# A change to a kernel

A Trainium2 kernel in raw Bass. Each change is traced through the code before it is run; then its result is given, and at the end why.

## The inputs

From the reference program:

~~~python
D_MODEL = 1024
BATCH = 1
SEQ = 512
DEPTH = 1
HEAD_DIM = 128
HEADS_PER_GROUP = 4
ATTN_GROUPS = ((128, 1), (512, 4), (2048, 16))
N_ATTN_GROUPS = len(ATTN_GROUPS)
ATTN_HEADS = HEADS_PER_GROUP * N_ATTN_GROUPS
ATTN_QK_WIDTH = ATTN_HEADS * HEAD_DIM
ATTN_OUT_WIDTH = HEADS_PER_GROUP * HEAD_DIM
BLOCK = 128
ROPE_THETA = 500000.0
ROPE_DIM = HEAD_DIM // 4
SSM_WIDTH = 512
SSM_GROUP = 16
SSM_GROUPS = SSM_WIDTH // SSM_GROUP
SSM_STATE = 64
DT_MIN = 0.001
DT_MAX = 0.1
D_FF = -(-8 * D_MODEL // (3 * 256)) * 256
PLE_DIM = 256
EPS = 1e-6
IN_WIDTH = 3 * ATTN_QK_WIDTH + SSM_WIDTH + 2 * D_MODEL
D_RNN = 1280
RNN_BLOCK = 64
N_RNN_BLOCKS = D_RNN // RNN_BLOCK
CONV_WIDTH = 4
LRU_C = 8.0
N_HEADS_MLA = 16
QK_NOPE = 64
QK_ROPE = 32
V_HEAD = 64
Q_LORA = 384
KV_LORA = 256
ROPE_THETA_2 = 10000.0
Q_BLOCK = 128
D_FF_2 = 2816
FFN_CONV = 3
D_IN = D_RNN + Q_LORA + KV_LORA + QK_ROPE + 2 * D_MODEL
_drawn_inputs = setup_inputs
def setup_inputs(seed=0):
    out = dict(first_inputs(seed))
    for name, value in second_inputs(seed + 1).items():
        if name != "x":
            out[name + "_2"] = value
    return out
def setup_inputs(seed=0):
    import zlib
    import numpy as np
    out = dict(_drawn_inputs(seed))
    spreads = {}
    factors = {'g_mix': 4.196,
     'a_re': 64.0,
     'a_im': 3.316,
     'log_dt': 3.399,
     'b_re': 4.681,
     'b_im': 4.644,
     'c_re': 4.599,
     'c_im': 4.662,
     'b_ada_2': 3.9,
     'norm1_g_2': 8.0,
     'conv_b_2': 7.179,
     'b_gate_a_2': 64.0,
     'b_gate_x_2': 59.294,
     'q_norm_g_2': 8.0,
     'w_uq_2': 2.888,
     'kv_norm_g_2': 8.0,
     'norm2_g_2': 8.0,
     'ffn_conv_b_2': 34.467,
     'final_g_2': 7.57}
    for name, (base, spread) in spreads.items():
        noise = np.random.default_rng([zlib.crc32(name.encode()), seed]).standard_normal(out[name].shape)
        drawn = base * np.exp(spread * noise) if base else spread * noise
        out[name] = __import__('jax').numpy.asarray(drawn.astype(out[name].dtype))
    for name, factor in factors.items():
        out[name] = (out[name] * factor).astype(out[name].dtype)
    return out
~~~

## The kernel

This version passes the check below. Parts that the changes do not touch are left out, as marked.

~~~python
import math
from contextlib import ExitStack
import numpy as np
import concourse.bass as bass
from concourse import mybir
F32 = mybir.dt.float32
F32R = mybir.dt.float32r
BF16 = mybir.dt.bfloat16
I32 = mybir.dt.int32
ALU = mybir.AluOpType
ACT = mybir.ActivationFunctionType
AX = mybir.AxisListType.X
ADD, SUB, MUL, MAX, MIN = ALU.add, ALU.subtract, ALU.mult, ALU.max, ALU.min
T = 512
CB = 8
W = CB * 128
NRAW, NHL = 4, 3
# ... lines 18 to 54 left out
class Counts:
# ... lines 56 to 63 left out
    def sig(self, kind, *key, by=1):
        name = SHARED.get(kind, kind)
        n = self.total.get(name, 0) + by
        self.total[name] = n
        if (kind,) + key in self.value:
            raise ValueError(f"{kind} {key} twice")
        self.value[(kind,) + key] = n
        return self.sem(kind), by
    def at(self, kind, *key):
        if self.known is None:
            return self.sem(kind), 1
        return self.sem(kind), self.known[(kind,) + key]
# ... lines 76 to 84 left out
XG, RBS = [(22, 23), (24, 25), (26, 27), (28, 29), (67, 68), (69, 70), (71, 72), (73, 74)], 66
N1 = [(2 * k, 2 * k + 1) for k in range(8)]
# ... lines 87 to 90 left out
LOW, HIGH, BB, CCP, PP, BL, CP, TT, BT, U4 = 30, 31, 32, 33, 34, (35, 36), 37, 40, (41, 42), 43
ER, EI, RW, DEC, BREP = 44, 45, 46, 47, (75, 76)
GR, GI, W1, W2, W3, H1, H2, Y4 = 48, 49, 50, 26, 27, 28, 29, 27
QT, KT, VT, VN, PT_, PR = (51, 54), (52, 55), (53, 56), (57, 58), (61, 62), (59, 60)
O = [[63 + 4 * g + h for h in range(4)] for g in range(3)]
AT = [(O[1][h], O[2][h]) for h in range(4)]
RN, RW2, SW = 77, 78, (46, 79)
ROWS = ((20, 21, 78), (58, 51, 52))
# ... lines 99 to 106 left out
CR, WADA, PART, POS2 = 20, (22, 24, 26), 28, 29
# ... lines 108 to 113 left out
QL, KL = [(49, 50), (30, 31), (72, 73)], [(32, 33), (47, 48)]
# ... lines 115 to 119 left out
QM, KM, PM, PTM, RM = (70, 71), (75, 78), 34, ((24, 25, 26, 27), (28, 29, 39, 40)), (79, 74)
GR2 = [66, 65, 64, 63, 62, 70, 71, 75]
ACTS2 = [(42 + 2 * m, 43 + 2 * m) for m in range(11)]
XS = [(20, 21), (22, 23), (24, 25), (26, 27), (28, 29), (42, 43), (44, 45), (46, 47)]
# ... lines 124 to 130 stand in the diff
SHUF = list(range(16, 32)) + list(range(16))
def perm(ap, d):
    return ap if d == 1 else ap.rearrange("p (r l) -> p l r", r=d)
def nat(ap, d):
    return ap if d == 1 else ap.rearrange("p (l r) -> p l r", r=d)
def program(nc, blocks, wst, xT, pT, small, consts, pos1, pos2, cT, wadaT, bcmp, ccmp, gblk, spare, spare2, us, ys, shd, out):
    ctx = ExitStack()
    with ctx:
        def sb(name, shape, dt=F32):
            return ctx.enter_context(nc.sbuf_tensor(name, shape, dt))
        raw = sb("raw", [128, NRAW * W])
        whi = sb("whi", [128, NHL * W], F32R)
        wlo = sb("wlo", [128, NHL * W], F32R)
# ... lines 144 to 158 left out
        B = [ctx.enter_context(nc.psum_tensor(f"bank{i}", [128, 512], F32))[:, :] for i in range(8)]
        counts = Counts(nc, ctx)
        sig, at = counts.sig, counts.at
        def now(kind):
            return counts.sem(kind), counts.total[kind]
        def F(i, n=1):
            return tf[i] if n == 1 else wide[i]
        def R(i):
            return tr[i]
# ... lines 168 to 171 left out
        first, done = {}, {}
        def made(name, m):
            return at("blk", done[name, m])
        def chunk_at(name, m):
            return first.get((name, m), 0) // CB
        def on_pool(c):
            return first.get(("uq", 0), 10 ** 6) // CB <= c <= first.get(("pm", 2), 0) // CB
        def lo_at(c):
            return at("log" if on_pool(c) else "lov", c)
        M_PREV, M_DIAG, M_BLK, M_LAST, FAR = 0, 128, 256, 896, 3.0e38
        def score_parts(g, part):
# ... lines 183 to 188 stand in the diff
        def tensor(e):
            count = [0]
            def blk(name, k, m, bank, hi, lo, start, stop):
                n = count[0]
                count[0] += 1
                c = n // CB
                if n == 0:
                    e.wait_ge(*at("lo_a"))
                elif n % CB == 0 or n == 4:
                    e.wait_ge(*lo_at(c))
                blocks[n:n + 1] = [(name, k, m[1] if type(m) is tuple else m)]
                first.setdefault((name, m), n)
                done[name, m] = n
# ... lines 202 to 204 left out
                e.matmul(bank, wlo[:, o:o + 128], hi, start=False, stop=stop).then_inc(*sig("blk", n))
            def proj(name, m, bank, ops, ks=None, k0=0, need=None):
                for k in range(len(ops)) if ks is None else ks:
                    if need:
                        e.wait_ge(*at("oplo", need, k))
                    hi, lo = ops[k]
                    blk(name, k0 + k, m, bank, R(hi), R(lo), k == 0, k == len(ops) - 1)
            def proj2(a, ma, ba, b, mb, bb, ops, need, k0=0):
                for k in range(len(ops)):
                    proj(a, ma, ba, ops, [k], k0, need)
                    proj(b, mb, bb, ops, [k], k0)
            def total(name, acc, bank, last=7):
                e.wait_ge(*at("acc", name, last))
# ... lines 218 to 238 left out
            def turn(bank, tile, n, kind, *key):
                for c in range(n):
                    ins = e.transpose(bank[:, c * 128:(c + 1) * 128], F(tile)[:, c * 128:(c + 1) * 128], ident[:, :])
                ins.then_inc(*sig(kind, *key))
# ... lines 243 to 245 left out
            for k in range(8):
                e.wait_ge(*at("oplo", "xg", k))
                for j in range(4):
                    proj("in", 36 + j, B[4 + j], XG, [k])
                if k == 5:
# ... lines 251 to 261 stand in the diff
                bank = B[2 + part]
# ... lines 263 to 271 stand in the diff
                ins.then_inc(*sig("sc", b, part))
# ... lines 273 to 279 stand in the diff
                    elif n < 2:
                        src, keys = p0[:, n * 128:(2 * n + 1) * 128], [0] if n == 0 else [0, 1]
# ... lines 282 to 294 stand in the diff
                e.wait_ge(*at("cp", j))
# ... lines 296 to 301 stand in the diff
                        o = 640 * c + 160 * k
                        ins = e.matmul(B[7][:, k * 128:(k + 1) * 128], b0, F(CP, 3)[:, o:o + 128], start=c == 0, stop=c == 1)
                ins.then_inc(*sig("direct", j))
            def ssm_b(j):
                e.wait_ge(*at("bT", j, 1))
                e.wait_ge(*at("u4", j, 3))
                for c in range(2):
                    for k in range(4):
                        ks = slice(k * 128, (k + 1) * 128)
                        ins = e.matmul(B[5 + c][:, ks], F(BT[c])[:, ks], F(U4)[:, ks], start=True, stop=True)
                ins.then_inc(*sig("bu", j))
            def ssm_c(j):
                e.wait_ge(*at("T", j, 3))
                e.wait_ge(*at("state", j))
                for k in range(4):
                    ks, o = slice(k * 128, (k + 1) * 128), 160 * k + 32
                    e.matmul(B[7][:, ks], F(TT)[:, ks], F(U4)[:, ks], start=True, stop=False)
                    e.matmul(B[7][:, ks], F(CP, 3)[:, o:o + 128], F(H1)[:, ks], start=False, stop=False)
                    ins = e.matmul(B[7][:, ks], F(CP, 3)[:, 640 + o:768 + o], F(H2)[:, ks], start=False, stop=True)
                ins.then_inc(*sig("c", j))
            def rows(kind, g):
                bank = B[2 + g]
# ... lines 324 to 330 stand in the diff
                    ins = e.transpose(bank[0:4, n * 128:(n + 1) * 128], stat[:, c0:c0 + 4], ident[:, :])
                ins.then_inc(*sig("rows", kind, g))
            def share(h):
                if h == 0:
                    e.wait_ge(*at("wts"))
                    e.wait_ge(*at("sel_r"))
                for g in range(3):
# ... lines 338 to 400 stand in the diff
            def bank(*freed_by):
                e.wait_ge(*at(*freed[-4]))
# ... lines 403 to 405 left out
            proj2("ap", 0, ba, "ap", 1, bb, AT, "at")
# ... lines 407 to 412 left out
            proj2("out", 0, ba, "out", 1, bb, N1, "mg")
# ... lines 414 to 441 left out
            def gate_rnn(i):
# ... lines 443 to 447 left out
                for c in range(2):
                    for x in range(2):
                        of, to = slice(64 * x, 64 * x + 64), slice(64 * (x ^ c), 64 * (x ^ c) + 64)
# ... lines 451 to 486 left out
            for hf in range(2):
                bs = []
                for k in range(2):
# ... lines 490 to 499 left out
                    hi, lo = KL[k]
# ... lines 501 to 734 left out
        def scalar(e):
            ready = [0]
            def prep(b):
                for c in range(ready[0], min(b // CB + 3, NCHUNK)):
                    e.wait_ge(*at("w%d" % (c % NRAW), c))
                    if c >= NHL:
                        e.wait_ge(*at("blk", CB * (c - NHL + 1) - 1))
                    e.activation(whi[:, c % NHL * W:(c % NHL + 1) * W], raw[:, c % NRAW * W:(c % NRAW + 1) * W],
                                 ACT.Copy).then_inc(*sig("hi", c))
                    ready[0] = c + 1
            def start_of(name, m):
                prep(first.get((name, m), 0))
# ... lines 747 to 772 left out
            def halves(name, n, w, ops, k0=0):
                for k in range(k0, n):
                    e.wait_ge(*at("w", name, k))
                    e.activation(R(ops[k][0]), F(w[k % len(w)]), ACT.Copy).then_inc(*sig("ophi", name, k))
# ... lines 777 to 781 left out
            def u_raw(j):
                e.wait_ge(*made("in", 36 + j))
                e.activation(F(U[j]).rearrange("p (r c) -> p c r", r=4), B[4 + j].rearrange("p (c r) -> p c r", r=4),
                             ACT.Copy).then_inc(*sig("u_raw", j))
            halves("n1", 8, (62, 63, 65), N1)
            def rope_table():
                e.wait_ge(*at("oplo", "n1", 7))
                e.activation(F(RBS).rearrange("p (r c) -> p c r", r=4), B[3].rearrange("p (c r) -> p c r", r=4),
                             ACT.Copy).then_inc(*sig("rb_sb"))
                e.wait_ge(*at("ang1", 0))
                e.activation(F(RS1), F(43), ACT.Sin).then_inc(*sig("sin", 1))
                e.wait_ge(*at("ang1", 1))
                e.activation(F(RC1), F(44), ACT.Sin).then_inc(*sig("cos", 1))
            def exps(b, part):
                g = b % 3
                h = b // 3
                e.wait_ge(*at("neg", b, part))
                for n, o, w in score_parts(g, part):
                    c, m = ST_D + g * 16 + n * 4 + h, ST_M + g * 16 + n * 4 + h
                    ins = e.activation(F(PR[part])[:, o:o + w], B[2 + part][:, o:o + w], ACT.Exp, scale=-1.0,
                                       bias=stat[:, m:m + 1], accum_out=stat[:, c:c + 1])
                ins.then_inc(*sig("p", b, part))
            def gate(j):
                e.wait_ge(*made("in", 40 + j))
                e.activation(F(GATE[j]), B[j % 2 if j < 15 else 4], ACT.Copy if j < 7 else ACT.Sigmoid).then_inc(*sig("gate", j))
            def rows(kind, g):
                e.wait_ge(*at("rows", kind, g))
                d = DIL[g]
                src = B[2 + g][0:4, :]
                src = src if d == 1 else src.rearrange("p (r l) -> p l r", r=d)
                e.activation(nat(F(ROWS[kind][g])[0:4, :], d), src, ACT.Copy).then_inc(*sig("rows_sb", kind, g))
            def attn_hi(h):
                e.wait_ge(*at("at_sum", h))
                e.activation(R(AT[h][0]), F(O[0][h]), ACT.Copy).then_inc(*sig("ophi", "at", h))
            def ssm_b(j):
                for c in range(2):
                    e.wait_ge(*at("bTp", j, c))
                    e.activation(F(BT[c]), B[5 + c], ACT.Copy).then_inc(*sig("bT", j, c))
            def ssm_again(j):
                e.wait_ge(*at("bl", j))
                for c in range(2):
                    src = F(BL[c]).rearrange("p (k r c) -> p k r c", k=4, r=4)[:, :, 0:1, :].to_broadcast([128, 4, 4, 32])
                    e.activation(F(BREP[c]).rearrange("p (k r c) -> p k r c", k=4, r=4), src, ACT.Copy).then_inc(
                        *sig("brep", j, c))
            def ssm_direct(j):
                e.wait_ge(*at("direct", j))
                t, b7 = (x.rearrange("p (k c) -> p k c", k=4) for x in (F(TT), B[7]))
                for r in range(4):
                    rs, o = slice(32 * r, 32 * r + 32), 32 * (3 - r)
                    e.activation(t[rs, :, o:128], b7[rs, :, 0:128 - o], ACT.Copy).then_inc(*sig("T", j, r))
# ... lines 832 to 861 stand in the diff
                        e.activation(F(ROWS[0][g])[0:4, :], F(ROWS[0][g])[0:4, :], ACT.Exp, scale=-1.0).then_inc(*sig("rex", g))
# ... lines 863 to 885 stand in the diff
                if a == 15:
                    attn_hi(0)
# ... lines 888 to 921 stand in the diff
                        e.activation(F(GATE[j]), F(GATE[j]), ACT.Sigmoid).then_inc(*sig("gsig", j))
                if a == 15:
                    attn_hi(1)
            prep(first.get(("in", 55), 0))
            gate(14)
            prep(first.get(("ap", 0), 0))
            gate(15)
            for m in range(2, 8):
                start_of("ap", m)
                if m == 2:
# ... lines 932 to 935 left out
                    for y in range(4):
                        e.wait_ge(*at("gelu", y))
                        e.activation(R(Y_OP[y][0]), F(U[y]), ACT.Copy).then_inc(*sig("ophi", "y", y))
            for m in range(8):
                start_of("gb", m)
                if m:
                    e.wait_ge(*at("mg", m - 1))
                    e.activation(R(N1[m - 1][0]), F(GATE[m - 1]), ACT.Copy).then_inc(*sig("ophi", "mg", m - 1))
                start_of("ga", m)
                e.wait_ge(*made("gb", m))
# ... lines 946 to 949 left out
            e.activation(R(N1[7][0]), F(GATE[7]), ACT.Copy).then_inc(*sig("ophi", "mg", 7))
            prep(first.get(("out", 0), 0) + 8)
            for k in range(2):
                e.wait_ge(*at("pT%d" % k))
                e.activation(R(P_OP[k][0]), F(P_RAW[k]), ACT.Copy).then_inc(*sig("ophi", "pl", k))
# ... lines 955 to 959 left out
            for m in range(8):
                start_of("pp", m)
                e.wait_ge(*made("pp", m))
# ... lines 963 to 1034 left out
            def lru_sigmoids(i):
# ... lines 1036 to 1038 left out
                for x in range(2):
                    to, of = slice(64 * x, 64 * x + 64), slice(64 - 64 * x, 128 - 64 * x)
# ... lines 1041 to 1125 left out
            def q_copy(h):
                e.wait_ge(*made("uq", h // 2))
                pair(h, QM, B[0], "mq", 1.0)
            def k_copy(h):
                e.wait_ge(*made("uk", h // 2))
                pair(h, KM, B[1], "km", SC2)
# ... lines 1132 to 1280 left out
        def vector(e):
            ready = [0]
            def prep(b):
                for c in range(ready[0], min(b // CB + 3, NCHUNK)):
                    ready[0] = c + 1
                    if not on_pool(c):
                        h = c % NHL * W
                        e.wait_ge(*at("hi", c))
                        e.tensor_tensor(wlo[:, h:h + W], raw[:, c % NRAW * W:(c % NRAW + 1) * W], whi[:, h:h + W].bitcast(F32),
                                        SUB).then_inc(*sig("lov", c))
            def start_of(name, m):
                prep(first.get((name, m), 0))
# ... lines 1293 to 1302 left out
                e.tensor_scalar(stat[:, so:so + 4], bank[:, 0:4], 1.0 / width, 1e-6, MUL, ADD).then_inc(*sig("var", name))
# ... lines 1304 to 1322 left out
            def modulated(name, rb, w, ops, so, sh, ahead, amid=3):
                for k in range(9):
# ... lines 1325 to 1331 left out
                    if k:
                        hi, lo = ops[k - 1]
# ... lines 1334 to 1337 left out
            def sincos(kind, src, tmp):
# ... lines 1339 to 1342 left out
                e.tensor_scalar(src, src, PI_IN, -PI_IN, MIN, MAX).then_inc(*sig(kind, 0))
                e.wait_ge(*at(kind, 0))
                then(e.tensor_scalar(tmp, src, HALF_PI, 2 * math.pi, ALU.is_gt, MUL))
                then(e.scalar_tensor_tensor(out=tmp, in0=src, scalar=HALF_PI, in1=tmp, op0=ADD, op1=SUB))
                e.tensor_scalar(tmp, tmp, PI_IN, -PI_IN, MIN, MAX).then_inc(*sig(kind, 1))
# ... lines 1348 to 1355 left out
            e.tensor_tensor(wlo[:, 0:512], raw[:, 0:512], whi[:, 0:512].bitcast(F32), SUB).then_inc(*sig("lo_a"))
            for k in range(8):
                hi, lo = XG[k]
# ... lines 1359 to 1361 left out
                if k == 0:
                    e.wait_ge(*at("hi", 0))
                    e.tensor_tensor(wlo[:, 512:W], raw[:, 512:W], whi[:, 512:W].bitcast(F32), SUB).then_inc(*sig("lov", 0))
# ... lines 1365 to 1387 left out
            diagonal("n1", ST_1, 60)
            prep(3 * CB)
            scaled("n1", 8, X_RAW, lambda k: col("g_mix", k), B[3], (62, 63, 65), N1)
            prep(5 * CB)
# ... lines 1392 to 1395 left out
            e.wait_ge(*at("cst"))
            e.memset(maskb[:, 384:768], 0.0)
# ... lines 1398 to 1404 stand in the diff
            def decay():
                for _ in range(8):
# ... lines 1407 to 1425 left out
            def inputs():
# ... lines 1427 to 1438 left out
            def step_powers():
# ... lines 1440 to 1456 left out
            def rope(a):
                d = DIL[a % 3]
                n, w = F(RN)[0:64, :], F(RW2)[0:64, :]
                e.wait_ge(*at("k_sb", a))
# ... lines 1461 to 1469 left out
            def top(b, part):
                h, g = b // 3, b % 3
                bank = B[2 + part]
                e.wait_ge(*at("sc", b, part))
                for n, o, w in score_parts(g, part):
                    c = ST_M + g * 16 + n * 4 + h
                    mo = M_PREV if w == 256 else M_BLK if g == 2 else M_DIAG
                    ins = e.tensor_tensor_reduce(bank[:, o:o + w], bank[:, o:o + w], maskb[:, mo:mo + w], -SCALE, FAR, ADD, MIN,
                                                 stat[:, c:c + 1])
                ins.then_inc(*sig("neg", b, part))
# ... lines 1480 to 1493 left out
            def ssm_scan(j):
                e.tensor_tensor_scan(F(W1), F(DEC), F(GR), 0.0, MUL, ADD)
                e.tensor_tensor_scan(F(W2), F(DEC), F(GI), 0.0, MUL, ADD).then_inc(*sig("scan", j))
            def ssm_y(j):
                e.wait_ge(*at("yj%d" % j, 3))
                e.scalar_tensor_tensor(out=F(YJ[j]), in0=F(U[j]), scalar=col("dskip", j), in1=F(YJ[j]), op0=MUL, op1=ADD).then_inc(
                    *sig("yt", j))
            def relative():
                m0, m1, m2 = (F(s)[0:4, :] for s in ROWS[0])
# ... lines 1503 to 1509 left out
            def weights():
# ... lines 1511 to 1524 left out
                for g in range(3):
                    ins = e.tensor_copy(R(SHARE[g])[0:4, :], F(ROWS[0][g])[0:4, :])
                then(ins)
                for g in range(3):
                    ins = e.tensor_tensor(R(SHARE[g])[32:36, :], F(ROWS[0][g])[0:4, :], R(SHARE[g])[0:4, :].bitcast(F32), SUB)
                ins.then_inc(*sig("wts"))
            def combine(h):
                for g in range(3):
                    e.wait_ge(*at("bc", h, g))
                    e.tensor_tensor(F(O[g][h]), F(O[g][h]), B[2 + g], MUL).then_inc(*sig("omul", h, g))
                e.wait_ge(*at("omul", h, 1))
# ... lines 1536 to 1556 stand in the diff
                    weights()
                if a == 15:
                    combine(0)
                if a == 16:
                    combine(3)
# ... lines 1562 to 1590 stand in the diff
                    combine(2)
                    low("at", 0, F(O[0][0]), *AT[0])
                if a == 16:
                    low("at", 3, F(O[0][3]), *AT[3])
            prep(first.get(("in", 55), 0))
            prep(first.get(("ap", 0), 0) + 8)
            for m in range(8):
# ... lines 1598 to 1601 left out
                e.wait_ge(*(at("gsig", m) if m < 7 else at("gate", 7)))
                e.wait_ge(*made("ap", m))
                e.tensor_tensor(F(GATE[m]), F(GATE[m]), B[m % 4], MUL).then_inc(*sig("ap", m))
            for m in range(8):
# ... lines 1606 to 1611 left out
                e.wait_ge(*made("ga", m))
# ... lines 1613 to 1620 left out
            for m in range(8):
# ... lines 1622 to 1624 left out
                e.wait_ge(*made("out", m))
# ... lines 1626 to 1671 left out
            def ada(m):
# ... lines 1673 to 1678 left out
                to = F(PART)[:, m:m + 1] if m < 48 else stat[:, 187 + m:188 + m]
# ... lines 1680 to 1683 left out
                e.scalar_tensor_tensor(out=scl[:, S_N1:S_N1 + 8], in0=mod[:, 8:16], scalar=1.0, in1=col("n1", 0, 8), op0=ADD, op1=MUL)
# ... lines 1685 to 1739 left out
            def raw_lo(name, k, ops, so):
                hi, lo = ops[k]
# ... lines 1742 to 1763 left out
            e.tensor_scalar(stat[:, ST_R12:ST_R12 + 4], B[4][:, 0:4], 1.0 / 1024, 1e-12, MUL, ADD).then_inc(*sig("var", "r12"))
# ... lines 1765 to 1900 left out
            def mrope(h):
                to = slice(64, 96) if h % 2 == 0 else slice(0, 32)
# ... lines 1903 to 2049 left out
        def gpsimd(e):
            ready = [0]
            def prep(b):
                for c in range(ready[0], min(b // CB + 3, NCHUNK)):
                    ready[0] = c + 1
                    if on_pool(c):
                        h = c % NHL * W
                        e.wait_ge(*at("hi", c))
                        e.tensor_tensor(wlo[:, h:h + W], raw[:, c % NRAW * W:(c % NRAW + 1) * W], whi[:, h:h + W].bitcast(F32),
                                        SUB).then_inc(*sig("log", c))
            def start_of(name, m):
                prep(first.get((name, m), 0))
# ... lines 2062 to 2149 left out
            def ssm_cp(j):
                dst = [F(CP, 3)[:, 640 * c:640 * c + 640].rearrange("p (k n c) -> p k n c", k=4, n=5) for c in range(2)]
                src = [half(F(CCP), 0), half(F(CCP), 1)]
# ... lines 2153 to 2237 left out
        def sync(e):
            ready = [0]
            def chunks(n):
                for c in range(ready[0], min(n, NCHUNK)):
                    ready[0] = c + 1
                    if c >= NRAW:
                        e.wait_ge(*lo_at(c - NRAW))
                    e.dma_start(raw[:, c % NRAW * W:(c % NRAW + 1) * W], wst[c]).then_inc(*sig("w%d" % (c % NRAW), c, by=16))
            def until(name, m):
                chunks(chunk_at(name, m) + 6)
            e.dma_start(sm[:, :], small[:, :]).then_inc(*sig("small", by=16))
            e.dma_start(raw[:, 0:512], wst[0][:, 0:512]).then_inc(*sig("sp0", "w", by=16))
            for k in range(8):
                e.dma_start(F(X_RAW[k]), xT[k]).then_inc(*sig("io%d" % k, 0, by=16))
                if k == 0:
                    e.dma_start(raw[:, 512:W], wst[0][:, 512:W]).then_inc(*sig("w0", 0, by=16))
# ... lines 2254 to 2256 left out
            e.dma_start(ident[:, :], consts[:, 0:128]).then_inc(*sig("ident", by=16))
# ... lines 2258 to 2260 left out
            e.dma_start(F(64), consts[:, 0:512]).then_inc(*sig("cst", by=16))
            e.dma_start(F(45), bcmp[:, :]).then_inc(*sig("bcmp", by=16))
            e.dma_start(F(CCP), ccmp[:, :]).then_inc(*sig("ccmp", by=16))
            def load_shift(x, so):
# ... lines 2265 to 2267 left out
                e.dma_start(F(CR, 2), shd[x].rearrange("p k -> (p k)").unsqueeze(0).to_broadcast([128, 1024])).then_inc(
                    *sig("shr", x, by=16))
            def load_u(j):
# ... lines 2271 to 2273 left out
                src = us[j].rearrange("(k q) (r c) -> q k r c", k=4, r=4)
                for r in range(4):
                    e.dma_start(F(U4)[32 * r:32 * r + 32, :].rearrange("q (k c) -> q k c", k=4), src[:, :, 3 - r, :]).then_inc(
                        *sig("u4", j, r, by=16))
            until("in", 16)
# ... lines 2279 to 2281 left out
            until("in", 25)
            e.wait_ge(*at("sin", 1))
            load_u(0)
            for j in range(4):
                if j == 3:
# ... lines 2287 to 2293 stand in the diff
                    load_u(j + 1)
                e.wait_ge(*at("ysd", j))
                dst = F(YJ[j]).rearrange("p (i c) -> p i c", i=4)
                src = ys[j].rearrange("(i q) (k c) -> q i k c", i=4, k=4)
                for k in range(4):
                    e.dma_start(dst[32 * k:32 * k + 32], src[:, :, k, :]).then_inc(*sig("yj%d" % j, k, by=16))
            until("ap", 7)
# ... lines 2301 to 2304 left out
            until("pp", 0)
            e.wait_ge(*made("ga", 7))
# ... lines 2307 to 2309 left out
            e.dma_start(F(CR, 2), cT[:, :]).then_inc(*sig("cT", by=16))
            for m in range(51):
# ... lines 2312 to 2322 left out
                e.dma_start(F(WADA[m % 3], 2), wadaT[m]).then_inc(*sig("wa%d" % (m % 3), m, by=16))
# ... lines 2324 to 2327 left out
            e.dma_start(F(WADA[0], 2), wadaT[51]).then_inc(*sig("wa0", 51, by=16))
# ... lines 2329 to 2331 left out
            e.wait_ge(*made("fd", (1, 7)))
# ... lines 2333 to 2344 left out
            e.wait_ge(*made("in2", 31))
# ... lines 2346 to 2388 left out
def lay_out(x):
# ... lines 2390 to 2393 left out
    parts = dict(
        g_mix=columns(x["g_mix"], 8), g_ffn=columns(x["g_ffn"], 8), g_final=columns(x["g_final"], 8),
        n1=columns(x["norm1_g_2"], 8), n2=columns(x["norm2_g_2"], 8), gf2=columns(x["final_g_2"], 8),
# ... lines 2397 to 2402 left out
        ldt=columns(np.repeat(x["log_dt"][0], 64), 16),
        if1=np.tile(invf1, 8)[:, None], sg1=np.tile(rs([-np.ones(16, f), np.ones(16, f)]), 4)[:, None],
        if2=np.tile(invf2, 8)[:, None], sg2=np.tile(rs([-np.ones(16, f), np.ones(16, f)]), 4)[:, None])
    small = np.empty((128, NSMALL), f)
    for n, w in SMALL:
        small[:, SOFF[n]:SOFF[n] + w] = parts[n]
    q, k = np.arange(128)[:, None], np.arange(128)[None, :]
    neg = f(-1e30)
    consts = np.zeros((128, 1152), f)
    consts[:, 0:128] = np.eye(128, dtype=f)
    consts[:, 128:256] = np.where(k >= q, f(0), neg)
    consts[:, 256:384] = np.where(k <= q, f(0), neg)
    consts[:, 384:512] = np.where((k <= q) & (k // 32 == q // 32), f(0), neg)
    consts[:, 512:640] = 1
    for h in range(4):
        consts[[h, 32 + h], 640 + h * 128:640 + (h + 1) * 128] = 1
    bc = np.empty((128, 2, 16, 16), f)
    cc = np.empty((128, 2, 16, 16), f)
    for c, (bn, cn) in enumerate((("b_re", "c_re"), ("b_im", "c_im"))):
        for g in range(32):
            i, half = g // 2, g % 2
            bc[64 * half:64 * half + 64, c, i, :] = x[bn][0, g]
            cc[64 * half:64 * half + 64, c, i, :] = np.asarray(x[cn][0, g]).T
    gb = np.zeros((5, 128, 2, 2, 128), f)
    for i in range(10):
        for c, n in enumerate(("w_gate_a_2", "w_gate_x_2")):
            for s in range(2):
                gb[i // 2, 64 * s:64 * s + 64, i % 2, c, 64 * s:64 * s + 64] = x[n][0, 2 * i + s]
    c_ = np.ascontiguousarray
# ... lines 2432 to 2456 left out
def kernel(**inputs):
# ... lines 2458 to 2467 left out
    us = nc.dram_tensor("us", (4, 128, T), F32, kind="Internal").ap()
    ys = nc.dram_tensor("ys", (4, 128, T), F32, kind="Internal").ap()
    shd = nc.dram_tensor("shd", (2, 128, 8), F32, kind="Internal").ap()
    blocks = []
    program(nc, blocks, wst, spare=spare, spare2=spare2, us=us, ys=ys, shd=shd, out=out, **args)
    arrays["wst"] = stream(x, blocks)
    r = run_bass_kernel_spmd(nc, [arrays], core_ids=[0])
    got = r.results[0]["out"]
    return np.ascontiguousarray(np.asarray(got)).reshape(1, T, 1024)
~~~

## The check

Each version is built for the chip and then run in the instruction-level simulator with its race detector on. The run must end, and the outputs must be finite and agree with the reference within bounds. A version can fail by a data race, a semaphore race, a deadlock, NaN or inf, wrong values, a read of memory that it has not written, or a refusal by the build. The simulator fills memory that was never written with NaN and refuses most reads of bytes that still belong to an earlier tile.

## Change 1, to the kernel above

~~~diff
--- before.py
+++ after.py
@@ -124,7 +124,7 @@
 XS2 = [(16, 17), (18, 19), (20, 21), (22, 23), (27, 28), (29, 30), (31, 32), (42, 43)]
 OG, OT = range(0, 8), range(8, 16)
 CG, CU = (64, 65, 66), (67, 68, 69)
-WIDE = {CP: 3, CR: 2, WADA[0]: 2, WADA[1]: 2, WADA[2]: 2, PM: 5}
+WIDE = {O[0][0]: 4, O[1][0]: 4, O[2][0]: 4, CP: 3, CR: 2, WADA[0]: 2, WADA[1]: 2, WADA[2]: 2, PM: 5}
 DIL = (1, 4, 16)
 SCALE = 1.0 / math.sqrt(128.0)
 SC2 = 1.0 / math.sqrt(96.0)
@@ -183,6 +183,11 @@
             if g:
                 return [(n, n * 128, 128) for n in range(4)]
             return [[(0, 0, 128), (1, 128, 256)], [(2, 0, 256), (3, 256, 256)]][part]
+        def ssm_step(a):
+            for j, s in enumerate((1, 5, 9, 12)):
+                if 0 <= a - s < 3:
+                    return j, a - s
+            return 0, None
         def prob(h, n):
             o = 1280 * (h % 2) + (1152, 896, 512, 0)[n]
             return wide[PM][:, o:o + (n + 1) * 128]
@@ -251,11 +256,38 @@
                     total("n1", 59, B[2])
                 if k == 6:
                     spread("n1", 60, B[3])
-            def free_a(s):
-                a, part = s // 3, s % 3
-                if a < 12:
-                    return at(("q_sb", "k_sb", "v_sb")[part], a)
-                return at("gate", s - 36)
+            def token_block(tile, g, n):
+                if g == 0:
+                    return R(tile)[:, n * 128:(n + 1) * 128]
+                if g == 1:
+                    return R(tile).rearrange("p (l r) -> p r l", r=4)[:, n, :]
+                return R(tile).rearrange("p (l r) -> p r l", r=16)[:, 4 * n:4 * n + 4, :]
+            def group_v(g):
+                for k in range(8):
+                    n0 = count[0]
+                    count[0] += 4
+                    c = n0 // CB
+                    if n0 % CB == 0:
+                        e.wait_ge(*lo_at(c))
+                    blocks[n0:n0 + 4] = [("in", k, 24 + 4 * g + x) for x in range(4)]
+                    for x in range(4):
+                        first.setdefault(("in", 24 + 4 * g + x), n0)
+                    o = c % NHL * W + n0 % CB * 128
+                    hi, lo = N1[k]
+                    for n in range(4):
+                        done["v", 4 * g + n] = n0 + n
+                        bank = B[n if g == 1 else 4 + n]
+                        if k == 0:
+                            if g == 0:
+                                e.wait_ge(*at("u_raw", n))
+                            elif g == 1:
+                                e.wait_ge(*(at("q_sb", 0), at("k_sb", 0), at("var", "n1"), at("rb_sb"))[n])
+                            else:
+                                e.wait_ge(*at("v_sb", 0, n))
+                        e.matmul(bank, token_block(hi, g, n), whi[:, o:o + 512], start=k == 0, stop=False)
+                        e.matmul(bank, token_block(lo, g, n), whi[:, o:o + 512], start=False, stop=False)
+                        e.matmul(bank, token_block(hi, g, n), wlo[:, o:o + 512], start=False, stop=k == 7).then_inc(
+                            *sig("blk", n0 + n))
             def score(b, part):
                 h, g = b // 3, b % 3
                 q, k = F(QT[b % 2]), F(KT[b % 2])
@@ -263,9 +295,13 @@
                 if part == 0:
                     e.wait_ge(*at("ropek", b))
                     if b:
-                        e.wait_ge(*at("o_sb", b - 1))
+                        e.wait_ge(*at("p", b - 1, 0))
+                    else:
+                        e.wait_ge(*at("v_sb", 1, 2))
                 elif b >= 3:
                     e.wait_ge(*at("pt1", b - 3))
+                else:
+                    e.wait_ge(*at("v_sb", 1, 3))
                 for n, o, w in score_parts(g, part):
                     k0 = (n - 1) * 128 if w == 256 else n * 128
                     ins = e.matmul(bank[:, o:o + w], q[:, n * 128:(n + 1) * 128], k[:, k0:k0 + w], start=True, stop=True)
@@ -273,7 +309,7 @@
             def values(b):
                 g = b % 3
                 e.wait_ge(*at("pt1" if g == 0 else "pt0", b))
-                vn, p0, p1 = F(VN[b % 2]), F(PT_[0]), F(PT_[1])
+                vn, p0, p1 = F(O[g][b // 3]), F(PT_[0]), F(PT_[1])
                 for n in range(4):
                     if g:
                         src, keys = p0[:, n * 128:(n + 1) * 128], [n]
@@ -282,13 +318,16 @@
                     else:
                         src, keys = p1[:, (n - 2) * 256:(n - 1) * 256], [n - 1, n]
                     for x, kb in enumerate(keys):
-                        ins = e.matmul(B[2][:, n * 128:(n + 1) * 128], vn[:, kb * 128:(kb + 1) * 128],
+                        ins = e.matmul(B[4][:, n * 128:(n + 1) * 128], vn[:, kb * 128:(kb + 1) * 128],
                                        src[:, x * 128:(x + 1) * 128], start=x == 0, stop=x == len(keys) - 1)
                 ins.then_inc(*sig("pv", b))
             def ssm_turn(j):
                 e.wait_ge(*at("bl", j))
                 if j:
                     e.wait_ge(*at("ssm_t", j - 1))
+                else:
+                    e.wait_ge(*at("v_sb", 2, 1))
+                    e.wait_ge(*at("v_sb", 2, 2))
                 for c in range(2):
                     turn(B[5 + c], BL[c], 4, "bTp", j, c)
             def ssm_direct(j):
@@ -296,6 +335,8 @@
                 e.wait_ge(*at("brep", j, 1))
                 if j:
                     e.wait_ge(*at("y4", j - 1))
+                else:
+                    e.wait_ge(*at("v_sb", 2, 3))
                 for k in range(4):
                     for c in range(2):
                         b0 = F(BREP[c])[:, k * 128:(k + 1) * 128]
@@ -324,7 +365,7 @@
                 if kind:
                     e.wait_ge(*at("rows_sb", 0, g))
                 else:
-                    e.wait_ge(*at(*(("o_sb", 11), ("pt1", 9), ("pt0", 11))[g]))
+                    e.wait_ge(*at(*(("p", 11, 0), ("pt1", 9), ("o_sb", 11))[g]))
                     e.wait_ge(*at("p", 11, 0))
                 for n in range(4):
                     c0 = (ST_D if kind else ST_M) + g * 16 + n * 4
@@ -338,63 +379,63 @@
                     if h:
                         e.wait_ge(*at("omul", h - 1, g))
                     e.matmul(B[2 + g], R(SELR)[0:64, h * 128:(h + 1) * 128], R(SHARE[g])[0:64, :], start=True, stop=True).then_inc(*sig("bc", h, g))
-            for a in range(17):
+            proj2("in", 0, B[0], "in", 12, B[1], N1, "n1")
+            for g in range(3):
+                group_v(g)
+            for a in range(1, 17):
                 b = a - 1
-                att = 0 <= b < 12
-                j, phase = (a - 3) // 3, (a - 3) % 3
-                if not 0 <= j < 4:
-                    phase = None
-                for part in range(3):
-                    s = 3 * a + part
-                    m = part * 12 + a % 3 * 4 + a // 3 if a < 12 else 40 + s - 36
-                    if a == 0 and part < 2:
-                        if part == 0:
-                            proj2("in", 0, B[0], "in", 12, B[1], N1, "n1")
-                        continue
-                    if s == 2:
-                        e.wait_ge(*at("u_raw", 2))
+                att = b < 12
+                j, phase = ssm_step(a)
+                for part in range(2 if a < 12 else 3):
+                    t = 3 * (a - 12) + part
+                    last = part == (1 if a < 12 else 2)
+                    if a < 12:
+                        m = part * 12 + a % 3 * 4 + a // 3
+                        bank = B[part]
+                        if a == 1:
+                            e.wait_ge(*at("v_sb", 1, part))
+                        else:
+                            e.wait_ge(*at(("q_sb", "k_sb")[part], a - 1))
                     else:
-                        e.wait_ge(*free_a(s - 2))
-                    bank = B[6 if s == 2 else s % 2]
-                    proj("in", m, bank, N1, range(4))
-                    if att and part == 0 and b:
-                        score(b, 0)
-                    if att and part == 1 and b % 3 == 0:
-                        score(b, 1)
-                    if att and part == 2 and b % 3 == 0:
-                        e.wait_ge(*at("p", b, 1))
-                        turn(B[3], PR[1], 4, "ptr1", b)
-                    proj("in", m, bank, N1, range(4, 8))
+                        m = 40 + t
+                        bank = B[t % 2]
+                        if t < 2:
+                            e.wait_ge(*at(("q_sb", "k_sb")[t], 11))
+                        else:
+                            e.wait_ge(*at("gate", t - 2))
+                    proj("in", m, bank, N1, range(3))
+                    if part == 0 and 2 <= a <= 13 and (a - 2) % 3 == 0:
+                        e.wait_ge(*at("p", a - 2, 1))
+                        turn(B[3], PR[1], 4, "ptr1", a - 2)
+                    proj("in", m, bank, N1, range(3, 6))
+                    if part == 0 and 2 <= a <= 13:
+                        values(a - 2)
+                    proj("in", m, bank, N1, range(6, 8))
                     if part == 0:
-                        if b == 0:
-                            score(0, 0)
                         if att:
-                            e.wait_ge(*at("v_sb", b))
-                            if b:
-                                e.wait_ge(*at("pt0", b - 1))
-                            else:
-                                e.wait_ge(*at("u_raw", 3))
-                            turn(B[4], VT[b % 2], 4, "vtr", b)
-                    if part == 1 and phase == 0:
-                        ssm_turn(j)
-                    if part == 1 and phase == 1:
-                        ssm_direct(j)
+                            score(b, 0)
+                            if b % 3 == 0:
+                                score(b, 1)
+                        if phase == 0:
+                            ssm_turn(j)
+                        if phase == 1:
+                            ssm_direct(j)
                     if part == 1 and att:
-                        e.wait_ge(*at("vn", b))
                         e.wait_ge(*at("p", b, 0))
+                        if b:
+                            e.wait_ge(*at("o_sb", b - 1))
+                        else:
+                            e.wait_ge(*at("v_sb", 2, 0))
                         turn(B[4], PR[0], 3 if b % 3 == 0 else 4, "ptr0", b)
-                    if part == 2:
-                        if att:
-                            values(b)
-                        if phase == 0:
-                            ssm_b(j)
-                        if phase == 2:
-                            ssm_c(j)
-                    if a == 13 and part < 2:
+                    if last and phase == 0:
+                        ssm_b(j)
+                    if last and phase == 2:
+                        ssm_c(j)
+                    if a == 13 and part:
                         for g in range(3):
-                            rows(part, g)
-                    if 8 <= s - 36 <= 11:
-                        share(s - 44)
+                            rows(part - 1, g)
+                    if a >= 12 and 8 <= t <= 11:
+                        share(t - 8)
             e.wait_ge(*at("pt0", 11))
             proj("in", 55, B[4], N1)
             freed = [("gate", 14), ("gate", 13), ("omul", 3, 0), ("omul", 3, 1)]
@@ -832,30 +873,60 @@
             def ssm_y(j):
                 e.wait_ge(*at("c", j))
                 e.activation(F(Y4), B[7], ACT.Copy).then_inc(*sig("y4", j))
-            for a in range(17):
+            def q_copy(a):
+                d = DIL[a % 3]
+                e.wait_ge(*made("in", a % 3 * 4 + a // 3))
+                if a:
+                    e.wait_ge(*at("ropek", a - 1))
+                e.activation(F(RN)[0:32, :], B[0][0:32, :], ACT.Copy).then_inc(*sig("qn", a))
+                e.activation(perm(F(QT[a % 2]), d), nat(B[0], d), ACT.Copy).then_inc(*sig("q_sb", a))
+            def k_copy(a):
+                d = DIL[a % 3]
+                e.wait_ge(*made("in", 12 + a % 3 * 4 + a // 3))
+                e.activation(F(RN)[32:64, :], B[1][0:32, :], ACT.Copy).then_inc(*sig("kn", a))
+                e.activation(perm(F(KT[a % 2]), d), nat(B[1], d), ACT.Copy).then_inc(*sig("k_sb", a))
+            def v_copies(g):
+                to = F(O[g][0], 4).rearrange("p (h c) -> p h c", h=4)
+                if g == 0:
+                    e.wait_ge(*at("masks"))
+                    e.wait_ge(*at("u", 3))
+                for n in range(4):
+                    e.wait_ge(*at("blk", done["v", 4 * g + n]))
+                    src = B[n if g == 1 else 4 + n].rearrange("p (h c) -> p h c", h=4)
+                    e.activation(to[:, :, n * 128:(n + 1) * 128], src, ACT.Copy).then_inc(*sig("v_sb", g, n))
+            start_of("in", 0)
+            start_of("in", 12)
+            q_copy(0)
+            k_copy(0)
+            rope_table()
+            for g in range(3):
+                for i in range(4):
+                    prep(first.get(("in", 24 + 4 * g), 0) + CB * i)
+                    if g and i == 0:
+                        v_copies(g - 1)
+            for a in range(1, 17):
                 b = a - 1
-                att = 0 <= b < 12
+                att = b < 12
                 m0 = a % 3 * 4 + a // 3
-                j, phase = (a - 3) // 3, (a - 3) % 3
-                if not 0 <= j < 4:
-                    phase = None
+                j, phase = ssm_step(a)
                 if a < 12:
                     start_of("in", m0)
                 else:
                     start_of("in", 40 + 3 * (a - 12))
+                if a == 1:
+                    v_copies(2)
                 if 2 <= a <= 13:
+                    if (a - 2) % 3 == 0:
+                        e.wait_ge(*at("ptr1", a - 2))
+                        e.activation(F(PT_[1]), B[3], ACT.Copy).then_inc(*sig("pt1", a - 2))
                     d = DIL[(a - 2) % 3]
                     e.wait_ge(*at("pv", a - 2))
-                    src = B[2] if d == 1 else B[2].rearrange("p (r l) -> p l r", r=d)
+                    src = B[4] if d == 1 else B[4].rearrange("p (r l) -> p l r", r=d)
                     e.activation(nat(F(O[(a - 2) % 3][(a - 2) // 3]), d), src, ACT.Copy).then_inc(*sig("o_sb", a - 2))
-                if 1 <= a <= 12:
-                    d = DIL[b % 3]
-                    e.wait_ge(*made("in", 24 + b % 3 * 4 + b // 3))
-                    e.activation(perm(F(VT[b % 2]), d), nat(B[(3 * b + 2) % 2 if b else 6], d), ACT.Copy).then_inc(*sig("v_sb", b))
                 if a > 12:
                     gate(3 * (a - 12) - 1)
-                if a in (6, 9, 12, 15):
-                    ssm_y((a - 6) // 3)
+                if a in (4, 8, 12, 15):
+                    ssm_y((4, 8, 12, 15).index(a))
                 if a == 14:
                     for g in range(3):
                         e.wait_ge(*at("rel", g))
@@ -863,23 +934,20 @@
                 if a == 16:
                     attn_hi(2)
                 if a < 12:
-                    d = DIL[a % 3]
+                    q_copy(a)
                     start_of("in", 12 + m0)
-                    e.wait_ge(*made("in", m0))
-                    if a:
-                        e.wait_ge(*at("ropek", a - 1))
-                    e.activation(F(RN)[0:32, :], B[3 * a % 2][0:32, :], ACT.Copy).then_inc(*sig("qn", a))
-                    e.activation(perm(F(QT[a % 2]), d), nat(B[3 * a % 2], d), ACT.Copy).then_inc(*sig("q_sb", a))
                 else:
                     start_of("in", 41 + 3 * (a - 12))
                     gate(3 * (a - 12))
                 if att:
-                    e.wait_ge(*at("vtr", b))
-                    e.activation(F(VN[b % 2]), B[4], ACT.Copy).then_inc(*sig("vn", b))
                     exps(b, 0)
-                if a == 13:
-                    for g in range(3):
-                        rows(0, g)
+                    if b % 3 == 0:
+                        exps(b, 1)
+                if phase == 0:
+                    ssm_b(j)
+                    ssm_again(j)
+                if phase == 1:
+                    ssm_direct(j)
                 if a == 14:
                     e.wait_ge(*at("selp"))
                     e.activation(R(SELR)[0:64, :], F(SELP)[0:64, :], ACT.Copy).then_inc(*sig("sel_r"))
@@ -888,34 +956,18 @@
                 if a == 16:
                     attn_hi(3)
                 if a < 12:
-                    start_of("in", 24 + m0)
-                    e.wait_ge(*made("in", 12 + m0))
-                    e.activation(F(RN)[32:64, :], B[(3 * a + 1) % 2][0:32, :], ACT.Copy).then_inc(*sig("kn", a))
-                    e.activation(perm(F(KT[a % 2]), d), nat(B[(3 * a + 1) % 2], d), ACT.Copy).then_inc(*sig("k_sb", a))
-                    if a == 0:
-                        rope_table()
+                    k_copy(a)
                 else:
                     start_of("in", 42 + 3 * (a - 12))
                     gate(3 * (a - 12) + 1)
-                if phase == 0:
-                    ssm_b(j)
-                    ssm_again(j)
-                if phase == 1 and not (att and b % 3 == 0):
-                    ssm_direct(j)
                 if att:
-                    if b % 3 == 0:
-                        exps(b, 1)
                     e.wait_ge(*at("ptr0", b))
                     w = 384 if b % 3 == 0 else 512
                     e.activation(F(PT_[0])[:, 0:w], B[4][:, 0:w], ACT.Copy).then_inc(*sig("pt0", b))
-                    if phase == 1 and b % 3 == 0:
-                        ssm_direct(j)
-                    if b % 3 == 0:
-                        e.wait_ge(*at("ptr1", b))
-                        e.activation(F(PT_[1]), B[3], ACT.Copy).then_inc(*sig("pt1", b))
                 if a == 13:
-                    for g in range(3):
-                        rows(1, g)
+                    for kind in range(2):
+                        for g in range(3):
+                            rows(kind, g)
                 if a == 14:
                     for j in range(7):
                         e.wait_ge(*at("gate", j))
@@ -1398,7 +1450,6 @@
             e.tensor_copy(maskb[:, 0:384], F(64)[:, 128:512])
             e.tensor_copy(maskb[:, 768:896], F(64)[:, 256:384]).then_inc(*sig("masks"))
             e.wait_ge(*at("masks"))
-            start_of("in", 24)
             e.wait_ge(*at("sin", 1))
             e.wait_ge(*at("cos", 1))
             then(e.tensor_scalar(F(RS1), F(RS1), col("sg1"), None, MUL))
@@ -1536,21 +1587,24 @@
                 then(e.tensor_tensor(F(O[0][h]), F(O[0][h]), F(O[1][h]), ADD))
                 e.wait_ge(*at("omul", h, 2))
                 e.tensor_tensor(F(O[0][h]), F(O[0][h]), F(O[2][h]), ADD).then_inc(*sig("at_sum", h))
-            for a in range(17):
+            rope(0)
+            for i in range(12):
+                prep(first.get(("in", 24), 0) + CB * i)
+                if i == 3:
+                    decay()
+                if i == 5:
+                    inputs()
+                if i == 7:
+                    step_powers()
+            for a in range(1, 17):
                 b = a - 1
-                att = 0 <= b < 12
+                att = b < 12
                 m0 = a % 3 * 4 + a // 3
-                j, phase = (a - 3) // 3, (a - 3) % 3
-                if not 0 <= j < 4:
-                    phase = None
+                j, phase = ssm_step(a)
                 if a < 12:
                     start_of("in", m0)
                 else:
                     start_of("in", 40 + 3 * (a - 12))
-                if att:
-                    top(b, 0)
-                if a == 1:
-                    decay()
                 if phase == 1:
                     ssm_in(j, 0)
                 if a == 14:
@@ -1562,29 +1616,25 @@
                     for y in range(4):
                         ssm_y(y)
                     low("at", 1, F(O[0][1]), *AT[1])
+                if att:
+                    top(b, 0)
+                    if b % 3 == 0:
+                        top(b, 1)
                 if a < 12:
                     start_of("in", 12 + m0)
                 else:
                     start_of("in", 41 + 3 * (a - 12))
-                if att and b % 3 == 0:
-                    top(b, 1)
-                if a == 1:
-                    inputs()
-                if a == 2:
-                    step_powers()
                 if phase == 1:
                     ssm_in(j, 1)
+                    ssm_scan(j)
                 if a == 15:
                     combine(1)
                 if a == 16:
                     low("at", 2, F(O[0][2]), *AT[2])
                 if a < 12:
-                    start_of("in", 24 + m0)
                     rope(a)
                 else:
                     start_of("in", 42 + 3 * (a - 12))
-                if phase == 1:
-                    ssm_scan(j)
                 if a == 13:
                     relative()
                 if a == 15:
@@ -2287,7 +2337,7 @@
                     until("in", 43)
                     e.wait_ge(*at("sc", 11, 0))
                     e.dma_start(F(SELP)[0:64, :], consts[0:64, 640:1152]).then_inc(*sig("selp", by=16))
-                until("in", (3 * j + 6) % 3 * 4 + (3 * j + 6) // 3 if j < 2 else 40 + 9 * (j - 2))
+                until("in", (5, 10, 40, 49)[j])
                 e.wait_ge(*at("y4", j))
                 e.dma_start(ys[j], F(Y4)).then_inc(*sig("ysd", j, by=16))
                 if j < 3:
~~~

### Trace

1. Hunks in order.
 - WIDE: four-tile views at tiles 63, 67 and 71.
 - `ssm_step`: SSM units start at a = 1, 5, 9, 12.
 - `group_v`: V is projected token-major for a whole group, into B4..B7 (g = 0, 2) or B0..B3 (g = 1).
 - `score`, `ssm_turn`, `ssm_direct`, `rows`: new waits. `values` moves from B2 to B4 and reads `F(O[g][b // 3])`.
 - Tensor loop: two projections per a < 12; values and ptr1 come one trip later.
 - Scalar: `q_copy`, `k_copy`, `v_copies`; the vtr/vn copies go.
 - Vector: `start_of("in", 24)` goes; decay, inputs and step_powers move into a prep loop.
 - Sync: new chunk targets.

2. Weight stream. The u projection takes blocks 0..31 and `proj2` takes 32..47. The groups take 48..79, 80..111 and 112..143. Each k starts at 0 or 4 modulo 8, so `n0 % CB * 128` is 0 or 512, and 512 columns fit one chunk half. The lo wait at `n0 % CB == 0` covers both halves. The four increments per k, `sig("blk", n0 + n)`, keep one per block, so scalar's reuse wait `blk 8*(c-2)-1` still names a chunk's last reader. The numbering agrees.

3. Is the V layout right? `("in", k, 24 + 4*g + x)` puts head x in columns 128x. For d = 4, block n holds tokens 4l+n. For d = 16 it holds residues 4n..4n+3, 32 tokens each. The old `perm(...)` placed token l*d+r at r*L+l, which is the same order. `to[:, :, n*128:...]` puts head h, block n in tile O[g][h], as `vn[:, kb*128:...]` reads it. The three hi/lo products are the same as in `blk`.

4. Operands: both are F32R, the stationary is 128 columns (strided, or [4, 32] for g = 2), the moving is 512, and the output is one bank. This fits the Trainium skill's TensorE limits. It does not state a rule against a stepped stationary.

5. Banks. Group 0 waits `u_raw n` before B4+n. Group 1 waits q_sb 0, k_sb 0, var n1 and rb_sb. Vector also reads B3 in `scaled`; rb_sb follows `oplo n1 7`, which comes after those reads. Group 2 waits `v_sb 0 n`. At a = 1, B0/B1 wait `v_sb 1 0/1`, B2/B3 wait `v_sb 1 2/3`, B4 waits `v_sb 2 0`, B5/B6 wait `v_sb 2 1` and `2 2`, and at a = 2 B7 waits `v_sb 2 3`. Every first reuse has a drain wait.

6. Tiles 63..74 are filled earlier. Tile 64 holds constants until `masks`, and 66 is RBS, used for u; `v_copies(0)` waits masks and `u 3`. Tiles 63 and 65 are n1 temporaries, and scalar has passed `oplo n1 7`. Tiles 67..74 were XG, read by tensor for "in" 36..39; scalar's `u_raw` waited for those. Uses of these tiles in the hidden bodies of decay, inputs and step_powers cannot be checked.

7. O over V: `o_sb` writes O[g][h] after `pv` of the same unit, the only reader of that V tile. Closed by `e.wait_ge(*at("pv", a - 2))`.

8. The wait `o_sb b-1` left score. Can PR[0] be overwritten under ptr0(b-1)? Scalar waited ptr0(b-1) for pt0 before reaching exps(b). B2 itself is released by `p b-1 0`. For QT[a%2], scalar passed `pv a-2`, later on tensor than score(a-2). PT_[0] for b is written after ptr0(b), which tensor issues after values(b-1) and after `o_sb b-1`. PR[1] and B3 are held by `pt1 b-3`.

9. B4 alternates ptr0(b), pt0, values(b), o_sb(b), ptr0(b+1). values waits pt0, or pt1, which scalar issues after pt0; ptr0 waits `o_sb b-1`. At the end `rows` g = 2 waits o_sb 11, g = 1 waits pt1 9 and g = 0 waits p 11 0.

10. Does the new start deadlock? Vector's `prep(5 * CB)` covers chunks below 8, so it waits hi 7. Scalar's `start_of("in", 0)` and `("in", 12)` reach only hi 6 (block 32, chunk 4, plus 3). Unless a left-out line prepares it earlier, hi 7 now follows `rope_table`, which waits ang1 from vector; formerly `start_of("in", 24)` came before it. In that case, if ang1 is issued before that prep there is no cycle; if after, there is one. The issuing line is left out, as are scalar lines 777 to 781, which could prepare more. The printed lines do not form a cycle. The removed vector `start_of("in", 24)`, which needed hi 8 before the sin wait, would have closed one for certain.

11. After that: scalar at g = 0 reaches hi 11, needing blk 71; vector's loop gives lo 8+i after rope(0), whose k_sb 0 is already issued. At g = 1, i = 0, hi 12 needs blk 79, lo 9. At g = 2, i = 0, hi 16 needs blk 111, before `v_copies(1)`; group 2 waits only v_sb 0, so it can run. At i = 3, hi 19 needs blk 135. No cycle.

12. Trip a = 1: tensor projects in 4, scores 0 both parts after ropek 0, runs ssm_turn(0), projects in 16, then ptr0, ssm_b(0). Scalar: v_copies(2), q_copy(1), prep, exps, ssm_b(0), k_copy(1), pt0. Vector: top 0, prep to chunk 21 (hi 21 needs blk 151, issued before), rope(1). `u4 0` needs sync past `until("in", 16)`: chunk 24 waits lo 20, which vector prepares at the trip's start. `until("in", 25)` is now a no-op.

13. Trips a = 4, 8, 12, 15: `ssm_y` follows ssm_c at 3, 7, 11, 14. Sync targets (5, 10, 40, 49) are the first blocks of those same trips, plus six chunks, beyond scalar's plus three. At a = 13, scalar issues gate 4 and then rows; tensor rows(0) follows t = 4, rows(1) waits rows_sb 0. No cycle. Gpsimd's order is left out, and no printed line conflicts with it.

14. Weighing: no printed line yields a fault. The riskiest new access is V written into tiles 63..66, closed by the waits on `masks` and `u 3` with `oplo n1 7` before. The remaining doubt is the start-up deadlock of step 10, then a hidden temporary in tiles 63..74. The forecast is a pass.

Verdict before the run: it passes the check (chance of passing: 69 in 100).

### Result

The version was refused by the build.

~~~text
AssertionError: matmul: the stationary operand (lhsT) lowers to [[512, 128], [1, 4], [16, 32]], which must be a [K, M] pattern with exactly one free dimension (got 3 dims including the partition dim); slice or rearrange lhsT so its free dims merge (the compiler back end: "RHS AP can only have one free dimension")
  line 2421, in program: @block.tensor
  line 2423, in _: tensor(e)
  line 384, in tensor: group_v(g)
  line 287, in group_v: e.matmul(bank, token_block(hi, g, n), whi[:, o:o + 512], start=k == 0, stop=False)
~~~

## Trying a fix

The message rejects the stationary operand of the first `e.matmul` in `group_v`: 128 partitions, then two free dims, [1, 4] and [16, 32], where one is allowed. `token_block` produces them only for g = 2, where `[:, 4 * n:4 * n + 4, :]` of the r=16 view takes four adjacent residues, 32 tokens each. Steps 1 and 16 cannot merge. Groups 0 and 1 were traced first and passed.
Step 4 of the trace accepted this pattern. A repair that keeps the tokens stationary and does not split the matmul needs 128 tokens at one step that still contain whole residue classes modulo 16. Tokens 4l+n do: residues n, n+4, n+8 and n+12. Q, K, output and row statistics must share that order, so `DIL` becomes (1, 4, 4), and the group's mask must join keys with equal l modulo 4. This avoids splitting each matmul into 32-column pieces.

~~~diff
--- before.py
+++ after.py
@@ -126,5 +126,5 @@
 CG, CU = (64, 65, 66), (67, 68, 69)
 WIDE = {O[0][0]: 4, O[1][0]: 4, O[2][0]: 4, CP: 3, CR: 2, WADA[0]: 2, WADA[1]: 2, WADA[2]: 2, PM: 5}
-DIL = (1, 4, 16)
+DIL = (1, 4, 4)
 SCALE = 1.0 / math.sqrt(128.0)
 SC2 = 1.0 / math.sqrt(96.0)
@@ -260,7 +260,5 @@
                 if g == 0:
                     return R(tile)[:, n * 128:(n + 1) * 128]
-                if g == 1:
-                    return R(tile).rearrange("p (l r) -> p r l", r=4)[:, n, :]
-                return R(tile).rearrange("p (l r) -> p r l", r=16)[:, 4 * n:4 * n + 4, :]
+                return R(tile).rearrange("p (l r) -> p r l", r=4)[:, n, :]
             def group_v(g):
                 for k in range(8):
@@ -2463,5 +2461,5 @@
     consts[:, 128:256] = np.where(k >= q, f(0), neg)
     consts[:, 256:384] = np.where(k <= q, f(0), neg)
-    consts[:, 384:512] = np.where((k <= q) & (k // 32 == q // 32), f(0), neg)
+    consts[:, 384:512] = np.where((k <= q) & (k % 4 == q % 4), f(0), neg)
     consts[:, 512:640] = 1
     for h in range(4):
~~~

Group 2 now uses the pattern that the build accepted for group 1. Tokens 4l+n and 4m+n share a residue modulo 16 exactly when l and m agree modulo 4, and the causal order is that of l, so every query keeps its keys. Counts and space do not change. A left-out line that assumes 16 or reuses the mask would give wrong values. The start-up order and early tile writes remain untested, so a pass is somewhat more likely than not. Chance of passing: 66 in 100.

The patched version read memory that it had not written, or went out of bounds.

~~~text
RuntimeError: Attempt to read data for sbuf tensor tile63 (id: 149) accessed memory that's potentially conflicting with
  - wide63 (line 154, 
~~~

### A second try, on top of the first

The build now accepts the kernel, so the first fault is gone and one that it hid shows. The message, cut after "line 154,", says that a read of `tile63` meets memory also under `wide63`. Change 1 added that view through `WIDE`. `v_copies(0)` writes V through `F(O[g][0], 4)`, which is `wide63` for g = 0. `values(0)` likely makes the refused read: its `vn` is `F(O[0][0])`, which is `tile63`, so these bytes still belong to `wide63`. The views at 67 and 71 repeat the slip. Reading through the wide view would leave `o_sb` writing single tiles inside it. Writing each head's block through its own tile gives V and O one owner, so the three views go; the fourth copy signals `v_sb`.

~~~diff
--- before.py
+++ after.py
@@ -125,5 +125,5 @@
 OG, OT = range(0, 8), range(8, 16)
 CG, CU = (64, 65, 66), (67, 68, 69)
-WIDE = {O[0][0]: 4, O[1][0]: 4, O[2][0]: 4, CP: 3, CR: 2, WADA[0]: 2, WADA[1]: 2, WADA[2]: 2, PM: 5}
+WIDE = {CP: 3, CR: 2, WADA[0]: 2, WADA[1]: 2, WADA[2]: 2, PM: 5}
 DIL = (1, 4, 4)
 SCALE = 1.0 / math.sqrt(128.0)
@@ -885,5 +885,4 @@
                 e.activation(perm(F(KT[a % 2]), d), nat(B[1], d), ACT.Copy).then_inc(*sig("k_sb", a))
             def v_copies(g):
-                to = F(O[g][0], 4).rearrange("p (h c) -> p h c", h=4)
                 if g == 0:
                     e.wait_ge(*at("masks"))
@@ -891,6 +890,8 @@
                 for n in range(4):
                     e.wait_ge(*at("blk", done["v", 4 * g + n]))
-                    src = B[n if g == 1 else 4 + n].rearrange("p (h c) -> p h c", h=4)
-                    e.activation(to[:, :, n * 128:(n + 1) * 128], src, ACT.Copy).then_inc(*sig("v_sb", g, n))
+                    src = B[n if g == 1 else 4 + n]
+                    for h in range(4):
+                        ins = e.activation(F(O[g][h])[:, n * 128:(n + 1) * 128], src[:, h * 128:(h + 1) * 128], ACT.Copy)
+                    ins.then_inc(*sig("v_sb", g, n))
             start_of("in", 0)
             start_of("in", 12)
~~~

V is written and read through the same single tiles, which `o_sb` later overwrites after `pv`. The four copies run in order on one engine and only the last increments, as in `exps`, so the `v_sb` counts stay. No space is added. The values of group 2 under the new token order, the later trips and left-out users of tiles 63 to 74 have not been checked yet. A pass is likely but not sure. Chance of passing: 67 in 100.

The patched version passed the check.

The run confirms both repairs together, not either V layout alone; nothing ran on a chip. The first patch removes the refused stationary pattern. The second only quiets the check: the four copies write the same values to the same bytes as the one wide copy did, and `values` was already ordered after them, since it waits for `pt0` or `pt1`, which scalar issues after `v_copies`. Together they give up the order by residue modulo 16 in group 2 and the four-tile destination of `v_copies`: each block takes four copies, 48 in all instead of 12. The token-major projection, its waits and the new schedule stay. That `values(0)` made the refused read was an inference from printed lines, and the run agrees with it.

## Why change 1 failed

The first rule comes from the build: a plain matmul's stationary operand has one free dimension, so a rearranged view qualifies only where its free steps merge. The residue step would have had to equal 32 * 16 = 512. Before the change, `blk` kept plain weight slices such as `wlo[:, o:o + 128]` stationary and the tokens moved, so no stepped view stood there.

The second rule comes from the check, which follows the names that own the bytes: it refuses most reads of bytes written through one tensor when they go through another laid over them while the bytes still belong to the first. Before the change V was copied into `F(VN[b % 2])` and read through that same name. `F(CP, 3)` shows the same care: its printed matmul reads go through the view that `ssm_cp` builds as its destination. The patched version gives V one name, `F(O[g][h])`, for the copy, the matmul and the later output.

On a chip. The build refuses this version, so no program exists and nothing reaches a chip.

The trace in hindsight. Step 4 went wrong. It named the operand, "strided, or [4, 32] for g = 2", then closed with "It does not state a rule against a stepped stationary." It tested 128 columns and the step, and passed over the number of free dimensions by taking a rule it had not found for a permission. The stationary operands printed outside `token_block` are plain column slices, so this form was new and needed its own check.

Step 3's token order holds for the version it traced, but it also matched the write through `to` to the read through `vn` by place alone. Steps 1 and 6 listed the four-tile views and looked at the tiles' former users, not at the second name that the change itself gave the same bytes. Step 14's "no printed line yields a fault" repeats both errors.

Step 10's possible start-up cycle rests on lines not shown; the patched version keeps that ordering and runs to the end. Its last sentence is false: the removed `start_of("in", 24)` would not have closed a cycle for certain. No ang1 is issued between it and the sin wait, so ang1 comes before it; scalar can then finish `rope_table` and issue hi 8, which needs blk 47 and hence only lo values that vector's `prep(5 * CB)` has already given.

To carry over. When a change makes a rearranged view the stationary operand of a plain matmul, write out its [step, count] pairs for each branch and check that the free dimensions merge into one; when it adds a wide view over existing tiles, check that bytes written through it are also read through it for as long as they belong to it.
